# A change to a kernel

A Trainium2 kernel in Tile. Each change is traced through the code before it is run; then its result is given, and at the end why.

## The inputs

From the reference program:

~~~python
D_MODEL = 1024
BATCH = 1
SEQ = 512
DEPTH = 1
PLE_DIM = 256
NORM_EPS = 1e-6
DA_HEADS = 4
DA_HEAD_DIM = 64
DA_V_DIM = 2 * DA_HEAD_DIM
DA_QK = DA_HEADS * 2 * DA_HEAD_DIM
DA_WIDTH = DA_HEADS * DA_V_DIM
DA_IN_WIDTH = 2 * DA_QK + DA_WIDTH
ROPE_THETA = 500000.0
ROT_DIM = DA_HEAD_DIM // 4
Q_BLOCK = 128
RW_HEAD = 64
RW_WIDTH = D_MODEL - DA_WIDTH
RW_HEADS = RW_WIDTH // RW_HEAD
DECAY_LORA = 64
AAA_LORA = 64
GATE_LORA = 128
RW_IN_WIDTH = 3 * RW_WIDTH + DECAY_LORA + AAA_LORA + GATE_LORA
RW_GN_EPS = 64e-5
IN_WIDTH = DA_IN_WIDTH + RW_IN_WIDTH
PEER_HEADS = 8
N_KEYS = 128
N_EXPERTS = N_KEYS * N_KEYS
PEER_TOPK = 16
PEER_QDIM = 256
PEER_HALF = PEER_QDIM // 2
TOKEN_BLOCK = 128
kernel_name = "hymba_diffattn_rwkv7_peer_block"
~~~

The reference program's inputs, by name, type and shape:

~~~text
x: float32 [1, 512, 1024]
p: float32 [1, 1, 512, 256]
positions: int32 [1, 512]
norm_mix_g: float32 [1, 1024]
w_in: float32 [1, 1024, 3328]
lam_q1: float32 [1, 64]
lam_k1: float32 [1, 64]
lam_q2: float32 [1, 64]
lam_k2: float32 [1, 64]
da_subln_g: float32 [1, 128]
rw_mu: float32 [1, 1792]
rw_w0: float32 [1, 512]
rw_w_up: float32 [1, 64, 512]
rw_a0: float32 [1, 512]
rw_a_up: float32 [1, 64, 512]
rw_g_up: float32 [1, 128, 512]
rw_k_k: float32 [1, 512]
rw_k_a: float32 [1, 512]
rw_r_k: float32 [1, 8, 64]
rw_ln_g: float32 [1, 512]
rw_ln_b: float32 [1, 512]
w_out: float32 [1, 1024, 1024]
norm_ffn_g: float32 [1, 1024]
peer_w_q: float32 [1, 1024, 2048]
peer_sub_keys: float32 [1, 8, 2, 128, 128]
peer_u: float32 [1, 16384, 1024]
peer_v: float32 [1, 16384, 1024]
norm_ple_g: float32 [1, 1024]
ple_gate_w: float32 [1, 1024, 1024]
ple_proj_w: float32 [1, 256, 1024]
norm_final_g: float32 [1024]
~~~

## The kernel

This version passes the check below. Parts that the changes do not touch are left out, as marked.

~~~python
import math
from contextlib import ExitStack
import numpy as np
import concourse.bass as bass
import concourse.tile as tile
from concourse import mybir
F32 = mybir.dt.float32
F32R = mybir.dt.float32r
F16 = mybir.dt.float16
I32 = mybir.dt.int32
U32 = mybir.dt.uint32
AF = mybir.ActivationFunctionType
OP = mybir.AluOpType
AX = mybir.AxisListType
PSUM = bass.MemoryType.PSUM
T = 512
D = 1024
NB = 4
KC = 8
RW0 = 1536
LORA0 = 3072
NEG = -3.0e38
EPS = 1e-6
# ... lines 24 to 29 stand in the diff
    def __init__(self, tc, a, dbg=None):
        self.tc, self.nc, self.a = tc, tc.nc, a
        self.dbg = dbg or {}
        self.flip = 0
    def debug(self, name, src, dst=None):
        if name in self.dbg:
            self.nc.sync.dma_start(self.a[name] if dst is None else dst, src)
    def setup(self, base, wp):
        nc = self.nc
        self.wp = wp
        self.ident = base.tile([128, 128], F32, name="ident")
        nc.gpsimd.memset(self.ident, 1.0)
        nc.gpsimd.affine_select(self.ident, self.ident, pattern=[[1, 128]], base=0, channel_multiplier=-1,
                                compare_op=OP.is_equal, fill=0.0)
        self.eps = base.tile([128, 1], F32, name="eps")
        nc.vector.memset(self.eps, EPS)
    def pool(self, ctx, name, bufs=1, **kw):
        if kw.get("space") != bass.MemoryType.DRAM:
            kw["reuse_waits"] = "tile"
        return ctx.enter_context(self.tc.tile_pool(name=name, bufs=bufs, **kw))
    def load_bcast(self, pool, name, n, **kw):
        t = pool.tile([128, n], F32, name="b_" + name, **kw)
        self.nc.sync.dma_start(t, bcast_row(self.a[name], n))
        return t
    def rsqrt(self, pool, x, cols, name):
# ... lines 55 to 57 left out
        bits = pool.tile([128, cols], I32, name=name + "i")
        nc.vector.tensor_scalar(bits, x.bitcast(I32), 1, None, op0=OP.logical_shift_right)
        guess = pool.tile([128, cols], I32, name=name)
        nc.vector.tensor_scalar(guess, bits, -1.0, float(0x5F3759DF), op0=OP.mult, op1=OP.add)
        y, t = guess.bitcast(F32), bits.bitcast(F32)
        for _ in range(3):
            nc.vector.tensor_tensor(t, y, half, op=OP.mult)
            nc.vector.tensor_tensor(t, t, y, op=OP.mult)
            nc.vector.scalar_tensor_tensor(y, t, 1.5, y, op0=OP.add, op1=OP.mult)
        return y
    def rstd(self, pool, ss, n, eps, cols=1, name="rs"):
        r = pool.tile([128, cols], F32, name=name + "m")
        self.nc.vector.tensor_scalar(r, ss, 1.0 / n, eps, op0=OP.mult, op1=OP.add)
        return self.rsqrt(pool, r, cols, name)
    def behind(self, i, first):
        self.tc.add_manual_dep(i.ins, first.ins.name, mybir.DependencyInfo(
            mybir.DependencyClass.NoSync, mybir.DependencyReason.DATA), reason="order")
    def squares(self, scr, h, ss):
        self.behind(self.nc.scalar.activation(scr, h, AF.Square, accum_out=ss), self.last_hi)
    def rms(self, r, ss):
# ... lines 78 to 95 stand in the diff
        for k0 in range(0, nk, 4):
            kn = min(4, nk - k0)
            ps = psum.tile([128, 4, 128], F32, name="tps", tag=tag)
            for k in range(kn):
                nc.tensor.transpose(ps[:, k, :], xn[:, (k0 + k) * 128:(k0 + k + 1) * 128], self.ident)
# ... lines 101 to 107 stand in the diff
        self.nc.sync.dma_start(raw[:, :n] if len(src.shape) == 2 else
                               raw[:, :n].rearrange("p (k n) -> p k n", k=src.shape[1]), src)
        return raw[:, :n]
    def halves_of(self, n):
        whi = self.wp.tile([128, D], F32R, name="whi", tag="hi", bufs=2)
        wlo = self.wp.tile([128, D], F32R, name="wlo", tag="lo", bufs=2)
        return whi[:, :n], wlo[:, :n]
    def halves(self, raw, eng=None):
        whi, wlo = self.halves_of(raw.shape[1])
        self.split(whi, wlo, raw, eng)
        return whi, wlo
    def stream(self, w, c0, n, nk=KC, eng=None, g=None):
        for k in range(0, nk, 2):
            raw = self.fetch(w[k * 128:(k + 2) * 128, c0:c0 + n].rearrange("(k p) n -> p k n", k=2))
# ... lines 122 to 128 stand in the diff
                    self.split(hi[:, s], lo[:, s], raw[:, s], eng, g[:, k + j:k + j + 1])
                yield k + j, hi[:, s], lo[:, s]
    def proj(self, psum, hi, lo, w, c0, n, consume, nk=KC, eng=None, g=None, midway=None):
        nc = self.nc
        accs = [psum.tile([128, 512], F32, name=f"acc{b}", tag="acc", bufs=4) for b in range(NB)]
        for k, whi, wlo in self.stream(w, c0, n, nk, eng, g):
            if midway and k == nk // 2:
                midway()
            for b in range(NB):
                s = slice(b * 128, b * 128 + 128)
                o = accs[b][:, :n]
                nc.tensor.matmul(o, hi[:, k, s], whi, start=(k == 0), stop=False)
                nc.tensor.matmul(o, hi[:, k, s], wlo, start=False, stop=False)
                nc.tensor.matmul(o, lo[:, k, s], whi, start=False, stop=(k == nk - 1))
        for b in range(NB):
            consume(b, accs[b][:, :n])
    def resident(self, pool, w, ks, eng=None, g=None):
        out = []
# ... lines 147 to 153 stand in the diff
            self.split(hi, lo, raw, eng[k % len(eng)] if eng else None, None if g is None else g[:, k:k + 1])
            out.append((hi, lo))
        return out
    def proj_block(self, psum, hi, lo, w, consume, bufs=4):
        nc = self.nc
        for e in range(2):
            d = slice(512 * e, 512 * e + 512)
            o = psum.tile([128, 512], F32, name="accr", tag="acc", bufs=bufs)
            for k, (whi, wlo) in enumerate(w):
                nc.tensor.matmul(o, hi[:, k], whi[:, d], start=(k == 0), stop=False)
                nc.tensor.matmul(o, hi[:, k], wlo[:, d], start=False, stop=False)
                nc.tensor.matmul(o, lo[:, k], whi[:, d], start=False, stop=(k == len(w) - 1))
# ... lines 166 to 220 left out
    def lambdas(self, pool):
        nc, a = self.nc, self.a
        lam = pool.tile([128, 4, 64], F32, name="lam")
        for i, nme in enumerate(("lam_q1", "lam_k1", "lam_q2", "lam_k2")):
# ... lines 225 to 233 left out
        nc.vector.tensor_scalar(self.nlam, self.nlam, -LAM_INIT, None, op0=OP.add)
    def rope_tables(self, pool, tmp):
        nc, a = self.nc, self.a
        n = NB * 8
        pi32 = tmp.tile([128, NB], I32, name="pi32")
# ... lines 239 to 251 left out
        def parts(v, bits, k=3):
            out, rest = [], v
            for i in range(k - 1):
                m, ex = math.frexp(rest)
                q = math.ldexp(round(math.ldexp(m, bits)), ex - bits)
                out.append(q)
                rest -= q
            out.append(float(np.float32(rest)))
# ... lines 260 to 262 left out
        def reduce(y, name):
            q = f(name + "q")
            nc.vector.tensor_scalar(q, y, 1.0 / (2 * math.pi), MAGIC, op0=OP.mult, op1=OP.add)
            nc.vector.tensor_scalar(q, q, MAGIC, None, op0=OP.subtract)
            for c in P:
                nc.vector.scalar_tensor_tensor(y, q, -c, y, op0=OP.mult, op1=OP.add)
        def high(y, step, name):
            h = f(name)
            m = MAGIC * step
            nc.vector.tensor_scalar(h, y, m, None, op0=OP.add)
            nc.vector.tensor_scalar(h, h, m, None, op0=OP.subtract)
# ... lines 274 to 278 left out
        for step, nme in ((2.0 ** 20, "h2"), (2.0 ** 9, "h1")):
            h = high(x0, step, nme)
            c = parts(math.remainder(step, 2 * math.pi), 12)
            y = f(nme + "y")
            nc.vector.tensor_scalar(y, h, c[0] / step, None, op0=OP.mult)
            reduce(y, nme)
            for cc in c[1:]:
                nc.vector.scalar_tensor_tensor(y, h, cc / step, y, op0=OP.mult, op1=OP.add)
            terms.append(y)
# ... lines 288 to 295 left out
        nc.scalar.activation(self.sin.rearrange("p b j -> p (b j)"), x0, AF.Sin)
        w = f("xw")
        nc.vector.tensor_scalar(x0, x0, math.pi / 2, None, op0=OP.add)
        nc.vector.tensor_scalar(w, x0, math.pi, -2 * math.pi, op0=OP.is_gt, op1=OP.mult)
        nc.vector.tensor_add(x0, x0, w)
# ... lines 301 to 307 stand in the diff
        nc = self.nc
        zs = {}
        zt = {}
        mu = self.p2("mu")
        nc.sync.dma_start(mu[:, :n], bcast_row(self.a["rw_mu"][:, g0:g0 + n], n))
        def consume(b, ps):
            z = self.p2("z")
            zt[b] = z
            nc.scalar.activation(z[:, :n], ps, AF.Copy, scale=rs[:, b:b + 1])
            zp = self.p2("zp")
# ... lines 318 to 322 left out
            nc.gpsimd.tensor_tensor(zp[:, :n], zp[:, :n], z[:, :n], op=OP.subtract)
            nc.gpsimd.tensor_tensor(zp[:, :n], zp[:, :n], mu[:, :n], op=OP.mult)
            o = alloc()
            nc.gpsimd.tensor_tensor(o, z[:, :n], zp[:, :n], op=OP.add)
            zs[b] = o
        return zs, consume
    def rw_keys(self, k):
        nc, sm, p2 = self.nc, self.small, self.p2
        kk = p2("kk")
        self.behind(nc.vector.tensor_mul(kk, k, self.k_k), self.last_lo)
        sq = p2("ksq")
        self.behind(nc.scalar.activation(sq, kk, AF.Square), self.last_hi)
        nr = sm.tile([128, 8], F32, name="knr")
        nc.vector.tensor_reduce(nr, sq.rearrange("p (h i) -> p h i", h=8), axis=AX.X, op=OP.add)
# ... lines 337 to 341 left out
    def rw_prepare(self, b, psum, r, k, v, kk, lx, st):
        nc = self.nc
        ident, sm, p2, p4 = self.ident, self.small, self.p2, self.p4
# ... lines 345 to 354 left out
        st["lg"] = sm.tile([128, 128], F32, name="lg", bufs=NB)
# ... lines 356 to 358 left out
        sw = p2("sw")
# ... lines 360 to 362 left out
        aa = p2("aa")
# ... lines 364 to 366 left out
        e_in, e_inv, e_ex, e_end = p2("e_in"), p2("e_inv"), p2("e_ex"), p2("e_end")
        nc.vector.scalar_tensor_tensor(e_ex, sw, EXPH, pc, op0=OP.mult, op1=OP.add)
        nc.scalar.activation(e_in, pc, AF.Exp)
        nc.scalar.activation(e_inv, pc, AF.Exp, scale=-1.0)
# ... lines 371 to 377 left out
        st["pc"] = sm.tile([128, 4, 4], F32, name="pcc", bufs=NB)
        nc.scalar.activation(st["pc"], pp, AF.Exp)
        yield
        ka = p2("ka")
        nc.vector.scalar_tensor_tensor(ka, aa, 1.0, self.k_a, op0=OP.subtract, op1=OP.mult)
        k2 = k
        nc.vector.scalar_tensor_tensor(k2, ka, 1.0, k, op0=OP.add, op1=OP.mult)
        bon = p2("bon")
        nc.gpsimd.tensor_tensor(bon, r, k2, op=OP.mult)
        nc.gpsimd.tensor_tensor(bon, bon, self.r_k, op=OP.mult)
        st["bonus"] = sm.tile([128, 8], F32, name="bonus", bufs=NB)
# ... lines 389 to 400 left out
        be, kt = aa, k2
# ... lines 402 to 407 left out
        for src, dst in ((be, bet), (al, art[:, :, 0, :]), (rt, art[:, :, 1, :]), (kt, ktt)):
# ... lines 409 to 442 left out
        for x, dram in ((aak, self.d_xg[b][:, 512:1024]), (ark, self.d_yk[b])):
            pg = psum.tile([128, 8, 64], F32, name="pg", tag="mm")
# ... lines 445 to 466 left out
    def rw_solved(self, b, st, post, psum):
# ... lines 468 to 470 left out
        for c in range(4):
            q = slice(32 * c, 32 * c + 32)
            td = self.td[b // 2]
            src = bass.AP(tensor=td.tensor, offset=td.offset + (b % 2 * 32 + c * 8) * 1024,
# ... lines 475 to 554 left out
            py = psum.tile([128, 4, 64], F32, name="py", tag="mm")
# ... lines 556 to 565 left out
                    nc.tensor.matmul(py[q, m, :], st["rp"][o, m, q], s[o, m, :], start=False,
                                     stop=(m == 3), skip_group_check=True)
# ... lines 568 to 603 left out
    def da_block(self, b, qT, kT, vs, psum, out):
# ... lines 605 to 608 left out
        for h in range(4):
# ... lines 610 to 623 left out
            nc.vector.scalar_tensor_tensor(p[0][:, :nk], p[1][:, :nk], st[:, 3:4], p[0][:, :nk], op0=OP.mult,
                                           op1=OP.add)
# ... lines 626 to 631 left out
            nc.scalar.activation(ah[:, :b + 1, :], pt[:, :b + 1, :], AF.Copy)
            av.append(ah)
            yield
        po = psum.tile([128, 4, 128], F32, name="po", tag="acc", bufs=4)
# ... lines 636 to 640 left out
        sq = self.p2("osq", [128, 4, 128])
        nc.scalar.activation(sq, po, AF.Square)
        nc.vector.tensor_reduce(ss, sq, axis=AX.X, op=OP.add)
# ... lines 644 to 647 left out
    def mixers(self, ocat_pool, psum):
        tc, nc, a = self.tc, self.nc, self.a
        w = a["w_in"]
        with ExitStack() as ctx:
            dram = self.pool(ctx, "mx_dram", space=bass.MemoryType.DRAM)
# ... lines 653 to 657 left out
            cpool = self.pool(ctx, "mx_const")
            self.small = self.pool(ctx, "mx_small", 2)
# ... lines 660 to 662 left out
            lo = act.tile([128, KC, T], F32R, name="ulo")
# ... lines 664 to 666 left out
            self.pages = self.pool(ctx, "mx_pages")
            xs = []
            for b in range(NB):
                xs.append(self.p4("x"))
                nc.sync.dma_start(xs[b], a["x"][b * 128:b * 128 + 128, :])
                self.transpose_split(psum, xs[b], hi, lo, b * 128, tag="mm")
# ... lines 673 to 678 left out
            p2, p4 = self.p2, self.p4
            zs = {}
            for tag, c0, n in (("k", 512, 512), ("l", 1536, 256), ("r", 0, 512), ("v", 1024, 512)):
                z, consume = self.shift_group(rs, (lambda: self.small.tile([128, 256], F32, name="zsl", bufs=NB))
                                              if tag == "l" else (lambda: p2("zs")), c0, n)
                self.proj(psum, hi, lo, w, RW0 + c0, n, consume, g=g, midway=None if zs else row_scales)
                zs[tag] = z
                if tag == "r":
                    kks = [self.rw_keys(zs["k"][b]) for b in range(NB)]
# ... lines 688 to 690 left out
            def eat_q(b, ps):
                z = p2("z")
                nc.scalar.activation(z, ps, AF.Copy, scale=rs[:, b:b + 1])
                qT[b] = p2("qT", [128, 4, 128])
                self.da_prepare(b, z, qT[b], psum)
            def eat_k(b, ps):
                z = p2("z")
                nc.scalar.activation(z, ps, AF.Copy, scale=rs[:, b:b + 1])
                self.da_prepare(b, z, kT, psum)
            def eat_v(b, ps):
                vs[b] = p2("dav")
# ... lines 702 to 713 stand in the diff
            post = self.pool(ctx, "mx_post", side="right")
            self.late_consts(cpool)
            def rw():
                s = None
                for b in range(NB):
                    self.rw_solved(b, sts[b], post, psum)
                    yield
                    yield from self.rw_states(b, sts[b], s, psum)
                    s = sts[b]["after"]
                    self.rw_out(b, sts[b], psum, ocat[b][:, 512:1024])
                    yield
            def da():
                for b in range(NB):
                    yield from self.da_block(b, qT[b], kT, vs, psum, ocat[b][:, 0:512])
# ... lines 728 to 742 stand in the diff
        with ExitStack() as ctx:
            act = self.pool(ctx, "op_act")
            w = self.resident(act, a["w_out"], range(2), (nc.vector, nc.gpsimd))
            for b in range(NB):
                nc.sync.dma_start(h[b], a["x"][b * 128:b * 128 + 128, :])
            for b in range(NB):
                hi, lo = first if b == 0 else (act.tile([128, KC, 128], F32R, name=f"o{x}{b}") for x in ("hi", "lo"))
                self.transpose_split(psum, ocat[b][:, 0:512], hi, lo, tag="mm")
                self.transpose_split(psum, ocat[b][:, 512:1024], hi, lo, k_to=4, tag="mm")
                if b == 0:
                    w += self.resident(act, a["w_out"], range(2, KC), (nc.vector, nc.gpsimd))
                def eat(e, ps):
                    d = slice(512 * e, 512 * e + 512)
                    nc.vector.tensor_tensor(h[b][:, d], ps, h[b][:, d], op=OP.add)
                    scr = act.tile([128, 512], F32, name="sqo", bufs=2)
                    nc.scalar.activation(scr, h[b][:, d], AF.Square, accum_out=ss[:, b, e:e + 1])
                self.proj_block(psum, hi, lo, w, eat)
    def top16(self, tmp, src, n, vals, idx):
        nc = self.nc
        nc.vector.max(vals[:, 0:8], src)
        nc.vector.max_index(idx[:, 0:8], vals[:, 0:8], src)
        rest = tmp.tile([128, n], F32, name=f"rest{n}", bufs=2)
        nc.vector.match_replace(rest, vals[:, 0:8], src, NEG)
        nc.vector.max(vals[:, 8:16], rest)
        nc.vector.max_index(idx[:, 8:16], vals[:, 8:16], rest)
    def retrieve(self, hi, lo, pool):
# ... lines 769 to 772 left out
        for i in range(8):
            runs.append((i, 1, 16 // (i + 1), n))
            n += 16 // (i + 1)
        runs.append((8, 8, 1, n))
        n += 8
        with ExitStack() as ctx:
            qp = self.pool(ctx, "q_t", 2)
            tmp = self.pool(ctx, "q_tmp", 2)
            sc = self.pool(ctx, "q_sc", 2, space=PSUM)
            keys = qp.tile([128, 16, 128], F32, name="keys", bufs=1)
            nc.sync.dma_start(keys, a["sub_keys"])
            num = qp.tile([128, n, 16], F16, name="num", bufs=1)
            nc.gpsimd.iota(num, pattern=[[1, n], [0, 16]], base=0, channel_multiplier=0,
                           allow_small_or_imprecise_dtypes=True)
            with ExitStack() as c2:
                psum = self.pool(c2, "q_psum", 4, space=PSUM)
                for cg in range(4):
                    accs = [psum.tile([128, 512], F32, name=f"accq{j}", tag="acc") for j in range(4)]
                    for k, whi, wlo in self.stream(a["peer_w_q"], cg * 512, 512, eng=nc.gpsimd if cg else nc.vector):
                        for j in range(4):
                            q = slice(j * 128, j * 128 + 128)
                            nc.tensor.matmul(accs[j], whi[:, q], hi[:, k, :], start=(k == 0), stop=False)
                            nc.tensor.matmul(accs[j], whi[:, q], lo[:, k, :], start=False, stop=False)
                            nc.tensor.matmul(accs[j], wlo[:, q], hi[:, k, :], start=False, stop=(k == KC - 1))
                    qT = qp.tile([128, 4, T], F32, name="qTp")
                    for j in range(4):
                        nc.scalar.activation(qT[:, j, :], accs[j], AF.Copy)
# ... lines 800 to 805 left out
            for b in (1, 2, 3, 0):
# ... lines 807 to 809 left out
                nc.vector.tensor_tensor(g, g, mx[:, :, None].to_broadcast([128, 8, 16]), op=OP.subtract)
                nc.scalar.activation(g, g, AF.Exp)
                sm = tmp.tile([128, 8], F32, name="gsm")
                nc.vector.tensor_reduce(sm, g, axis=AX.X, op=OP.add)
# ... lines 814 to 816 left out
    def pick(self, b, cg, ps, tmp, num, n, runs, ids, best):
# ... lines 818 to 823 left out
        nc.vector.tensor_scalar(sf[:, :, 0, :], si[:, :, 0, :], float(NKEY), None, op0=OP.mult)
# ... lines 825 to 827 left out
        for i, ni, nj, at in runs:
            m = max(ni, nj)
            nc.vector.tensor_tensor(cand[:, :, at:at + m], sv[:, :, 0, i:i + ni].to_broadcast([128, 2, m]),
                                    sv[:, :, 1, 0:nj].to_broadcast([128, 2, m]), op=OP.add)
            for h in range(2):
# ... lines 833 to 835 left out
                nc.scalar.activation(cid[:, h, at:at + m], sf[:, h, many, at2:at2 + m], AF.Identity,
# ... lines 837 to 840 left out
        p16 = tmp.tile([128, 2, 16], F16, name="p16")
        nc.vector.tensor_copy(p16, pos)
        oh = tmp.tile([128, 2, n, 16], F16, name="oh1")
        for j in range(2):
            nc.vector.tensor_tensor(oh[:, j], num, p16[:, j, None, :].to_broadcast([128, n, 16]), op=OP.is_equal)
        for j in range(2):
            sel = tmp.tile([128, n, 16], F32, name="sel")
            nc.gpsimd.tensor_tensor(sel, oh[:, j], cid[:, j, :, None].to_broadcast([128, n, 16]), op=OP.mult)
            nc.vector.tensor_reduce(ids[b][:, 2 * cg + j, :], sel.rearrange("p c k -> p k c"), axis=AX.X, op=OP.add)
    def peer(self, acc0, hdram, rp, hi, lo, xn0, u2, close):
# ... lines 851 to 865 stand in the diff
                src = a["peer_uT"][c].rearrange("p k j -> p (k j)") if kind == "H" else \
                    a["peer_v"][c * 128:c * 128 + 128, :]
# ... lines 868 to 875 stand in the diff
                    s = slice(k * 128, k * 128 + 128)
# ... lines 877 to 886 stand in the diff
                else:
# ... lines 888 to 894 stand in the diff
                ticks += [("H", n), ("V", n - 1)]
            ticks.append(("V", NKEY - 1))
            ctx_a = ExitStack()
            ps_h = self.pool(ctx_a, "pe_psH", 2, space=PSUM)
            ids, gate = self.retrieve(*u2)
            close()
            for i in range(3):
                fetch(ticks[i])
# ... lines 903 to 916 stand in the diff
            ghi = cst.tile([128, NT], F16, name="ghi")
            glo = cst.tile([128, NT], F16, name="glo")
            iot = cst.tile([128, 128, TB], F16, name="iot")
            nc.gpsimd.iota(iot, pattern=[[1, 128], [0, TB]], base=0, channel_multiplier=0,
                           allow_small_or_imprecise_dtypes=True)
            idx = cst.tile([128, 128], I32, name="idx")
            hid0 = cst.tile([128, 128], F32, name="hid0")
            for b in range(1, NB):
                s = slice((b - 1) * 128, b * 128)
# ... lines 926 to 932 stand in the diff
                nc.vector.tensor_copy(ij[:, :, s], it[:, 1:3])
                nc.vector.tensor_scalar(ghi[:, s], pt[:, 1, :], GS, None, op0=OP.mult)
                nc.vector.scalar_tensor_tensor(glo[:, s], pt[:, 1, :], GS, ghi[:, s], op0=OP.mult, op1=OP.subtract)
            nc.vector.tensor_copy(idx, ids[0].rearrange(flat))
# ... lines 937 to 973 stand in the diff
                    s = slice(b * 128, b * 128 + 128)
                    if c == 0:
                        for e in range(2):
                            outs[b, e] = psum.tile([128, 512], F32, name=f"po{b}{e}")
                    for lhs, rhs in ((chi, vhi), (chi, vlo), (clo, vhi)):
                        for e in range(2):
# ... lines 980 to 985 stand in the diff
                queue += [("U", k) for k in range(hh * 16, hh * 16 + 16)]
                queue.append(("G", hh))
                queue += [("V", k) for k in range(hh * 16, hh * 16 + 16)]
            rows = {}
            state = {"issued": 0, "used": 0}
            def issue(upto):
                while state["issued"] < min(upto, len(queue)):
                    kind, k = queue[state["issued"]]
                    state["issued"] += 1
                    if kind == "G":
                        continue
                    row = rp.tile([128, D], F32, name="row", bufs=ROWS)
                    nc.gpsimd.indirect_dma_start(out=row, out_offset=None, in_=a["peer_u" if kind == "U" else "peer_v"],
                                                 in_offset=bass.IndirectOffsetOnAxis(ap=idx[:, k:k + 1], axis=0))
                    rows[kind, k] = row
            def use():
# ... lines 1002 to 1008 stand in the diff
                    nc.vector.scalar_tensor_tensor(row, row, 1.0, xn0, op0=OP.mult, op1=OP.mult,
                                                   accum_out=hid0[:, k:k + 1])
                elif kind == "V":
                    row = rows.pop((kind, k))
                    nc.vector.scalar_tensor_tensor(acc0, row, hid0[:, k:k + 1], acc0, op0=OP.mult, op1=OP.add)
                else:
                    s = slice(k * 16, k * 16 + 16)
# ... lines 1016 to 1035 stand in the diff
                        fetch(ticks[i + 3])
                    else:
# ... lines 1038 to 1060 stand in the diff
                    for e in range(2):
                        d = slice(512 * e, 512 * e + 512)
                        nc.vector.tensor_tensor(res[b][:, d], outs[b, e], res[b][:, d], op=OP.add)
        return res
    def ple_proj(self, tmp, psum, pd):
        nc, a = self.nc, self.a
        phi = tmp.tile([128, 2, T], F32R, name="phi", bufs=1)
        plo = tmp.tile([128, 2, T], F32R, name="plo", bufs=1)
        pr = tmp.tile([128, 2, T], F32, name="praw", bufs=1)
        nc.sync.dma_start(pr, a["pT"].rearrange("(k p) t -> p k t", k=2))
        self.split(phi, plo, pr, nc.gpsimd)
        w = [self.halves(self.fetch(a["ple_proj_w"][k * 128:(k + 1) * 128, :]), nc.gpsimd) for k in range(2)]
        for b in range(NB):
            pp = tmp.tile([128, D], F32, name="pp")
            def eat(e, ps):
                nc.scalar.activation(pp[:, 512 * e:512 * e + 512], ps, AF.Copy)
            s = slice(b * 128, b * 128 + 128)
            self.proj_block(psum, phi[:, :, s], plo[:, :, s], w, eat, bufs=2)
            nc.sync.dma_start(pd[b], pp)
    def tail(self, h, pd):
        nc, a = self.nc, self.a
        with ExitStack() as ctx:
            act = self.pool(ctx, "t_act")
            tmp = self.pool(ctx, "t_tmp", 2)
            psum = self.pool(ctx, "t_psum", 2, space=PSUM)
            g = act.tile([128, KC], F32, name="g_ple")
            nc.sync.dma_start(g, a["norm_ple_gT"])
            hs = [[act.tile([128, KC, 128], F32R, name=f"t{x}{b}") for x in ("hi", "lo")] for b in range(NB)]
            w = self.resident(act, a["ple_gate_w"], range(KC), (nc.vector,), g)
            gf = self.load_bcast(act, "norm_final_g", D)
            pp = [act.tile([128, D], F32, name=f"pp{b}") for b in range(NB)]
# ... lines 1092 to 1096 left out
            for b in range(NB):
                ssb = tmp.tile([128, 1], F32, name="ss")
                self.squares(tmp.tile([128, D], F32, name="sqs"), h[b], ssb)
                self.rms(rs[:, b:b + 1], ssb)
            for b in range(NB):
                ss = tmp.tile([128, 2], F32, name="ssf")
                def eat(e, ps):
                    d = slice(512 * e, 512 * e + 512)
                    sg = tmp.tile([128, 512], F32, name="psg")
                    nc.scalar.activation(sg, ps, AF.Sigmoid, scale=rs[:, b:b + 1])
# ... lines 1107 to 1112 left out
                r = self.rstd(tmp, r, D, EPS, name="fin")
                for e in range(2):
                    d = slice(512 * e, 512 * e + 512)
# ... lines 1116 to 1118 left out
    def build(self):
        nc, a = self.nc, self.a
        with ExitStack() as ctx:
            base = self.pool(ctx, "base")
            self.setup(base, self.pool(ctx, "weights"))
            octx = ExitStack()
            class Late:
                pool = None
                def tile(s, *args, **kw):
                    s.pool = s.pool or self.pool(octx, "ocat", side="right")
                    return s.pool.tile(*args, **kw)
# ... lines 1130 to 1133 left out
            hp = self.pool(ctx, "h")
            h = [hp.tile([128, D], F32, name="h0")]
# ... lines 1136 to 1138 left out
            h += [hx.tile([128, D], F32, name=f"h{b}") for b in range(1, NB)]
# ... lines 1140 to 1148 left out
            with ExitStack() as c2:
# ... lines 1150 to 1156 left out
                lo = qp.tile([128, KC, T], F32R, name="u2lo")
# ... lines 1158 to 1222 left out
~~~

## The check

Each version is built for the chip and then run in the instruction-level simulator with its race detector on. The run must end, and the outputs must be finite and agree with the reference within bounds. A version can fail by a data race, a semaphore race, a deadlock, NaN or inf, wrong values, a read of memory that it has not written, or a refusal by the build. The simulator fills memory that was never written with NaN and refuses most reads of bytes that still belong to an earlier tile. Tile gives a tile its slot at its first write; tiles of one tag take their slots in the order in which the code first writes them, while other ready work may be reordered; a deadlock over slots is found when the kernel is built. The race detector takes semaphore waits and drains, with what follows from them, as order. Queue order serves between TensorE's matmuls and transposes, except in the row-tile case below; on another engine it does not order a compute instruction's write after an earlier compute instruction's read, whatever the distance. It also counts as data races, when nothing orders them, two engines on one PSUM bank and 32-partition quadrant, reads included; two matmuls from different row tiles of one tiling mode into one bank and quadrant; and two Pool instructions in which different Q7 cores both read or both write the same 16 partitions, the cores being counted from each operand's start partition. A wait on an engine's compute instruction covers its earlier compute instructions. Most reads of SBUF or PSUM bytes last written under another tensor's name are refused, padding included.

## Change 1, to the kernel above

~~~diff
--- before.py
+++ after.py
@@ -24,6 +24,11 @@
 LAM_INIT = 0.8 - 0.6 * math.exp(-0.3 * 0)
 EXPH = math.exp(-0.5)
 NKEY = 128
+PREPARE = (0, "q", 1, 2, "k", 3, "v")
+PACE = (0, 0, 1, 4)
+STEPS = 4
+DA0 = (3, (2,))
+DA1 = (1, (0,))
 def bcast_row(ap, n):
     return bass.AP(tensor=ap.tensor, offset=ap.offset, ap=[[0, 128], [1, n]])
 class Kernel:
@@ -78,18 +83,21 @@
         nc = self.nc
         nc.scalar.activation(r, ss, AF.Sqrt, bias=self.eps, scale=1.0 / D)
         nc.vector.reciprocal(r, r)
-    def split(self, hi, lo, src, eng=None, g=None):
+    def split_later(self, hi, lo, src, eng=None, g=None):
         nc = self.nc
         eng = eng or nc.vector
         if g is not None and eng is nc.gpsimd:
             eng.tensor_scalar(src, src, g, None, op0=OP.mult)
             g = None
-        if g is None:
-            self.last_hi = nc.scalar.activation(hi, src, AF.Copy)
-            self.last_lo = eng.tensor_tensor(lo, src, hi.bitcast(F32), op=OP.subtract)
-        else:
-            self.last_hi = nc.scalar.activation(hi, src, AF.Copy, scale=g)
-            self.last_lo = eng.scalar_tensor_tensor(lo, src, g, hi.bitcast(F32), op0=OP.mult, op1=OP.subtract)
+        self.last_hi = nc.scalar.activation(hi, src, AF.Copy, **({} if g is None else {"scale": g}))
+        def rest():
+            if g is None:
+                self.last_lo = eng.tensor_tensor(lo, src, hi.bitcast(F32), op=OP.subtract)
+            else:
+                self.last_lo = eng.scalar_tensor_tensor(lo, src, g, hi.bitcast(F32), op0=OP.mult, op1=OP.subtract)
+        return rest
+    def split(self, *args, **kw):
+        self.split_later(*args, **kw)()
     def transpose_split(self, psum, xn, hi, lo, t0=0, k_to=0, tag="tp"):
         nc = self.nc
         nk = xn.shape[1] // 128
@@ -101,7 +109,7 @@
             d = slice(k_to + k0, k_to + k0 + kn)
             self.split(hi[:, d, t0:t0 + 128], lo[:, d, t0:t0 + 128], ps[:, :kn, :])
     def fetch(self, src, pattern=None):
-        raw = self.wp.tile([128, D], F32, name="wraw", tag="raw", bufs=4)
+        raw = self.wp.tile([128, D], F32, name="wraw", tag="raw", bufs=3)
         n = 1
         for x in src.shape[1:]:
             n *= x
@@ -122,7 +130,7 @@
             if g is None:
                 hi, lo = self.halves(raw, eng)
             else:
-                hi, lo = self.halves_of(2 * n)
+                hi, lo = self.halves_of(raw.shape[1])
             for j in range(2):
                 s = slice(j * n, (j + 1) * n)
                 if g is not None:
@@ -147,7 +155,7 @@
         for k in ks:
             raw = self.fetch(w[k * 128:(k + 1) * 128, :])
             if k < 2:
-                hi, lo = self.halves_of(D)
+                hi, lo = self.halves_of(raw.shape[1])
             else:
                 hi = pool.tile([128, D], F32R, name=f"rhi{k}")
                 lo = pool.tile([128, D], F32R, name=f"rlo{k}")
@@ -301,7 +309,7 @@
         nc.vector.tensor_scalar(x0, x0, lim, -lim, op0=OP.min, op1=OP.max)
         nc.scalar.activation(self.cos.rearrange("p b j -> p (b j)"), x0, AF.Sin)
     def p2(self, name, shape=(128, 512), dt=F32):
-        return self.pages.tile(list(shape), dt, name=name, tag="p2", bufs=30)
+        return self.pages.tile(list(shape), dt, name=name, tag="p2", bufs=32)
     def p4(self, name, shape=(128, 1024), dt=F32):
         return self.pages.tile(list(shape), dt, name=name, tag="p4", bufs=12)
     def shift_group(self, rs, alloc, g0, n):
@@ -702,12 +710,15 @@
                 nc.scalar.activation(vs[b], ps, AF.Copy, scale=rs[:, b:b + 1])
             sts = [{} for b in range(NB)]
             solve = self.rw_solve(0)
-            for b in range(NB):
-                for i, _ in enumerate(self.rw_prepare(b, psum, zs["r"][b], zs["k"][b], zs["v"][b], kks[b], zs["l"][b], sts[b])):
-                    for _ in range((0, 0, 1, 3)[b]):
-                        next(solve, None)
-                if b < 3:
-                    self.proj(psum, hi, lo, w, 512 * b, 512, (eat_q, eat_k, eat_v)[b], g=g)
+            for step in PREPARE:
+                if isinstance(step, int):
+                    b = step
+                    for _ in self.rw_prepare(b, psum, zs["r"][b], zs["k"][b], zs["v"][b], kks[b], zs["l"][b], sts[b]):
+                        for _ in range(PACE[b]):
+                            next(solve, None)
+                else:
+                    i = "qkv".index(step)
+                    self.proj(psum, hi, lo, w, 512 * i, 512, (eat_q, eat_k, eat_v)[i], g=g)
             c1.close()
             ocat = [ocat_pool.tile([128, D], F32, name=f"ocat{b}") for b in range(NB)]
             ocat_pool.first = [ocat_pool.tile([128, KC, 128], F32R, name=f"o{x}0") for x in ("hi", "lo")]
@@ -728,15 +739,17 @@
             for _ in solve:
                 pass
             solve, rw, da = self.rw_solve(1), rw(), da()
-            for i in range(11):
-                for _ in range(3):
+            for i in range(-(-31 // STEPS)):
+                for _ in range(STEPS):
                     next(solve, None)
                 next(rw, None)
-                if i % 2:
+                if i % DA0[0] in DA0[1]:
                     next(da, None)
-            for g in (rw, da):
-                for _ in g:
-                    pass
+            for i, _ in enumerate(rw):
+                if i % DA1[0] in DA1[1]:
+                    next(da, None)
+            for _ in da:
+                pass
             return ocat
     def out_proj(self, ocat, first, h, ss, psum):
         nc, a = self.nc, self.a
@@ -851,15 +864,18 @@
         tc, nc, a = self.tc, self.nc, self.a
         NT = T - 128
         GS = 2.0 ** 14
-        SUB, GRP, TB, AHEAD, ROWS = 8, 32, 16, 36, 5
-        NSUB = GRP // SUB
+        GRP, TB, AHEAD, ROWS = 64, 8, 42, 4
+        PRE = 18
+        PR = 4
+        PT = PR * NT // GRP
+        PAGE = PR * NT
         NQ = NT // TB
         flat = "p h k -> p (h k)"
         with ExitStack() as ctx:
             dram = self.pool(ctx, "pe_dram", space=bass.MemoryType.DRAM)
             wp = self.wp
             cst, slots, cp, gp = [None] * 4
-            gt, outs, weights, cs = {}, {}, {}, {}
+            outs, weights, cs = {}, {}, {}
             ahead = [dram.tile([128, NT], F32, name=f"ahead{n}") for n in range(AHEAD)]
             def fetch(tick):
                 kind, c = tick
@@ -868,8 +884,11 @@
                 weights[tick] = self.fetch(src)
             def halves(tick):
                 kind, c = tick
-                weights[tick] = self.halves(weights[tick], nc.gpsimd if kind == "H" or c < AHEAD - 1 else nc.vector)
-            def hidden(c, psum):
+                raw = weights[tick]
+                weights[tick] = self.halves_of(raw.shape[1])
+                return self.split_later(*weights[tick], raw,
+                                        nc.gpsimd if kind == "H" or c < AHEAD - 1 else nc.vector)
+            def hidden(c, psum, among=()):
                 whi, wlo = weights.pop(("H", c))
                 ps = psum.tile([128, NT], F32, name="phid", tag="hid")
                 for k in range(KC):
@@ -877,10 +896,12 @@
                     nc.tensor.matmul(ps, whi[:, s], hi[:, k, :], start=(k == 0), stop=False)
                     nc.tensor.matmul(ps, whi[:, s], lo[:, k, :], start=False, stop=False)
                     nc.tensor.matmul(ps, wlo[:, s], hi[:, k, :], start=False, stop=(k == KC - 1))
+                    if k % 3 == 0 and k // 3 < len(among):
+                        among[k // 3]()
                 if c < AHEAD:
                     g = rp.tile([128, D], F32, name="row", bufs=ROWS)[:, :NT]
                 else:
-                    g = cp.tile([128, NT], F32, name="gelu", bufs=4)
+                    g = cp.tile([128, NT], F32, name="gelu", bufs=3)
                 nc.scalar.activation(g, ps, AF.Gelu)
                 if c < AHEAD:
                     nc.sync.dma_start(ahead[c], g)
@@ -888,7 +909,7 @@
                     cs[c] = g
             def recall(c):
                 if c < AHEAD:
-                    cs[c] = cp.tile([128, NT], F32, name="gelu", bufs=4)
+                    cs[c] = cp.tile([128, NT], F32, name="gelu", bufs=3)
                     nc.sync.dma_start(cs[c], ahead[c])
             ticks = [("H", n) for n in range(AHEAD)] + [("V", n) for n in range(AHEAD - 1)]
             for n in range(AHEAD, NKEY):
@@ -903,14 +924,16 @@
             def run_ahead(upto):
                 for i in range(nahead[0], upto):
                     fetch(ticks[i + 3])
-                    halves(ticks[i])
+                    halves(ticks[i])()
                     hidden(ticks[i][1], ps_h)
                 nahead[0] = max(nahead[0], upto)
             nahead = [0]
-            run_ahead(AHEAD // 2)
+            run_ahead(PRE)
             ps_a = self.pool(ctx_a, "pe_psA", 3, space=PSUM)
             cst = self.pool(ctx, "pe_c")
-            slots = self.pool(ctx, "pe_slots", 7)
+            gates = self.pool(ctx, "pe_gates").tile([128, PAGE + GRP * NT], F32, name="gates")
+            first = gates[:, PAGE:].rearrange("p (i t) -> p i t", i=GRP)
+            second = gates[:, :GRP * NT].rearrange("p (m i t) -> p i m t", i=GRP, t=PT)
             cp = self.pool(ctx, "pe_cc", 2)
             gp = self.pool(ctx, "pe_g", 2)
             ij = cst.tile([128, 2, NT], F16, name="ij")
@@ -926,7 +949,8 @@
                 pt = ps_a.tile([128, 2, 128], F32, name="ptg", tag="g")
                 for i, src in enumerate((ids[b], gate[b])):
                     nc.tensor.transpose(pt[:, i, :], src.rearrange(flat), self.ident)
-                it = gp.tile([128, 3, 128], I32, name="it", bufs=1)
+                it = rp.tile([128, D], F32, name="row", bufs=ROWS)[:, :NT].bitcast(I32)
+                it = it.rearrange("p (x t) -> p x t", x=3)
                 nc.vector.tensor_copy(it[:, 0], pt[:, 0, :])
                 nc.vector.tensor_scalar(it[:, 1], it[:, 0], 7, None, op0=OP.logical_shift_right)
                 nc.vector.tensor_scalar(it[:, 2], it[:, 0], 127, None, op0=OP.bitwise_and)
@@ -937,37 +961,38 @@
             iT, jT = ij[:, 0], ij[:, 1]
             def gate_hot(grp, q):
                 jj = gp.tile([128, 128, TB], F16, name="jj")
-                oh = gp.tile([128, GRP, TB], F16, name="oh", bufs=1)
                 gi = gp.tile([128, 2, GRP, TB], F16, name="gi")
                 i0 = grp * GRP
                 s = slice(q * TB, q * TB + TB)
                 def spread(v, n):
                     return v[:, None, s].to_broadcast([128, n, TB])
                 nc.vector.tensor_tensor(jj, iot, spread(jT, 128), op=OP.is_equal)
-                nc.vector.tensor_tensor(oh, iot[:, i0:i0 + GRP, :], spread(iT, GRP), op=OP.is_equal)
-                nc.vector.tensor_tensor(gi[:, 0], oh, spread(ghi, GRP), op=OP.mult)
-                nc.vector.tensor_tensor(gi[:, 1], oh, spread(glo, GRP), op=OP.mult)
-                return grp, q, jj, gi
-            def gate_dense(grp, q, jj, gi, psum):
-                ps = psum.tile([128, TB, GRP], F32, name="pg", tag="g")
-                s = slice(q * TB, q * TB + TB)
-                for t in range(TB):
-                    nc.tensor.matmul(ps[:, t, :], jj[:, :, t], gi[:, 0, :, t], start=True, stop=False)
-                    nc.tensor.matmul(ps[:, t, :], jj[:, :, t], gi[:, 1, :, t], start=False, stop=True)
-                for g in range(NSUB):
-                    k = grp * NSUB + g
-                    if q == 0:
-                        gt[k] = slots.tile([128, SUB, NT], F32, name="gates")
-                    nc.scalar.activation(gt[k][:, :, s], ps[:, :, g * SUB:(g + 1) * SUB].rearrange("p t i -> p i t"),
-                                         AF.Copy, scale=1.0 / GS)
+                nc.vector.tensor_tensor(gi[:, 1], iot[:, i0:i0 + GRP, :], spread(iT, GRP), op=OP.is_equal)
+                nc.vector.tensor_tensor(gi[:, 0], gi[:, 1], spread(ghi, GRP), op=OP.mult)
+                nc.vector.tensor_tensor(gi[:, 1], gi[:, 1], spread(glo, GRP), op=OP.mult)
+                return [(grp, q * TB + t, t, jj, gi) for t in range(0, TB, 4)]
+            def gate_dense(grp, at, t0, jj, gi, psum):
+                ps = psum.tile([128, 4, 2, GRP], F32, name="pg", tag="g")
+                for t in range(4):
+                    nc.tensor.matmul(ps[:, t], jj[:, :, t0 + t], gi[:, :, :, t0 + t], start=True, stop=True)
+                o = second[:, :, at // PT, at % PT:at % PT + 4] if grp else first[:, :, at:at + 4]
+                nc.scalar.activation(o, ps[:, :, 0, :].rearrange("p t i -> p i t"), AF.Copy)
+                nc.vector.tensor_tensor(o, ps[:, :, 1, :].rearrange("p t i -> p i t"), o, op=OP.add)
             def weigh(c):
                 g = cs.pop(c)
-                nc.vector.tensor_tensor(g, g, gt[c // SUB][:, c % SUB, :], op=OP.mult)
+                if c < GRP:
+                    nc.vector.tensor_tensor(g, g, first[:, c], op=OP.mult)
+                else:
+                    gm = g.rearrange("p (m t) -> p m t", t=PT)
+                    nc.vector.tensor_tensor(gm, gm, second[:, c - GRP], op=OP.mult)
+                cs[c] = g
+            def weighed(c):
+                g = cs[c]
                 chi = cp.tile([128, NT], F32R, name="chi")
                 clo = cp.tile([128, NT], F32R, name="clo")
-                self.split(chi, clo, g)
+                self.split(chi, clo, g, g=1.0 / GS)
                 cs[c] = chi, clo
-            def combine(c, psum):
+            def combine(c, psum, among=()):
                 vhi, vlo = weights.pop(("V", c))
                 chi, clo = cs.pop(c)
                 for b in range(NB - 1):
@@ -980,6 +1005,8 @@
                             nc.tensor.matmul(outs[b, e], lhs[:, s], rhs[:, 512 * e:512 * e + 512],
                                              start=(c == 0 and rhs is vhi and lhs is chi),
                                              stop=(c == NKEY - 1 and lhs is clo))
+                    if b < len(among):
+                        among[b]()
             g0 = gate[0].rearrange(flat)
             queue = []
             for hh in range(8):
@@ -1002,7 +1029,7 @@
                 if state["used"] >= len(queue):
                     return
                 kind, k = queue[state["used"]]
-                issue(state["used"] + ROWS)
+                issue(state["used"] + 1)
                 state["used"] += 1
                 if kind == "U":
                     row = rows.pop((kind, k))
@@ -1016,20 +1043,21 @@
                     nc.scalar.activation(hid0[:, s], hid0[:, s], AF.Gelu)
                     nc.vector.tensor_mul(hid0[:, s], hid0[:, s], g0[:, s])
             plan = {n: [] for n in range(NKEY)}
-            for g in range(1, NKEY // GRP):
-                n0, n1 = (g - 1) * GRP + 9, g * GRP - 2
-                for q in range(NQ):
-                    plan[n0 + q * (n1 - n0) // NQ].append((g, q))
             for q in range(NQ):
-                gate_dense(*gate_hot(0, q), ps_a)
-                run_ahead(AHEAD // 2 + (q + 1) * (AHEAD // 2) // NQ)
+                m, j = divmod(q * TB, PT)
+                plan[max(0, m * PR - 1) + j // TB].append((1, q))
+            for q in range(NQ):
+                for x in gate_hot(0, q):
+                    gate_dense(*x, ps_a)
+                run_ahead(PRE + (q + 1) * (AHEAD - PRE) // NQ)
             ctx_a.close()
             with tc.tile_pool(name="pe_psB", bufs=1, space=PSUM, reuse_waits="tile") as ph, tc.manual_schedule():
                 hot, res = [], []
                 for c in range(3):
                     recall(c)
-                halves(ticks[AHEAD])
+                halves(ticks[AHEAD])()
                 weigh(0)
+                weighed(0)
                 for i in range(AHEAD, len(ticks)):
                     kind, n = ticks[i]
                     if i + 3 < len(ticks):
@@ -1038,23 +1066,35 @@
                         r = rp.tile([128, D], F32, name="row", bufs=ROWS)
                         nc.sync.dma_start(r, hdram[len(res)])
                         res.append(r)
+                    ready, hot = [lambda x=x: gate_dense(*x, ph) for x in hot], []
                     if i + 1 < len(ticks):
-                        halves(ticks[i + 1])
-                    ready, hot = hot, []
+                        rest = halves(ticks[i + 1])
+                    else:
+                        def rest():
+                            pass
                     if kind == "H":
-                        hidden(n, ph)
+                        issue(state["used"] + ROWS)
+                        hidden(n, ph, ready)
+                        rest()
                         use()
-                        use()
+                        if n > GRP or n % 2:
+                            use()
                     else:
+                        rest()
+                        if n:
+                            issue(state["used"] + ROWS)
                         recall(n + 3)
-                        combine(n, ph)
                         if n + 1 < NKEY:
                             weigh(n + 1)
-                        hot = [gate_hot(*x) for x in plan[n]]
-                        for _ in range(0 if hot and n < AHEAD - 1 else 1):
+                        for x in plan[n]:
+                            hot.extend(gate_hot(*x))
+                        if n >= AHEAD - 1:
                             use()
-                    for x in ready:
-                        gate_dense(*x, ph)
+                        if n + 1 < NKEY:
+                            weighed(n + 1)
+                        combine(n, ph, ready)
+                        if n < AHEAD - 1 and n % 2 and n > 1:
+                            use()
                 while state["used"] < len(queue):
                     use()
                 for b in range(NB - 1):
~~~

### Trace

1. Hunks in order:
   - Constants `PREPARE`, `PACE`, `STEPS`, `DA0`, `DA1` are added.
   - `split` becomes `split_later` (ACT now, subtract later) plus a wrapper.
   - Tag `raw` goes from 4 to 3 slots.
   - `halves_of` takes `raw.shape[1]` in two places.
   - Tag `p2` goes from 30 to 32 slots.
   - The mixers' prepare/projection order changes, and so does the rw/da/solve interleave.
   - `peer` gets GRP 64, TB 8, AHEAD 42 and ROWS 4.
   - One `gates` tile with overlapping views `first` and `second` replaces the slots.
   - `gelu` goes from 4 to 3 slots, and `it` moves into a `row` tile.
   - `gate_dense` is rewritten on one PSUM bank.
   - `weigh`/`weighed` are split, `issue` and `use` are re-paced, and `among` callbacks are added.

2. `split_later`. `rest` closes over `g`, `eng`, `src`, `hi`, `lo`. The `g = None` for Pool is set before `rest` runs, so Pool's pre-scale is not applied twice. The wrapper calls `rest` at once, so `last_hi` and `last_lo` stay defined for `behind`. `raw.shape[1]` is 2n in `stream` and D in `resident`, the old values. This closes.

3. `raw` with three slots. `run_ahead` issues `fetch(ticks[i + 3])` before `halves(ticks[i])`. At i=0, raws 0, 1, 2 are live and raw 3 has no slot. Does that lock? This part is outside `manual_schedule`. `halves(0)` needs only raw 0 and hi/lo slots, so it is ready work that may go ahead and release raw 0. First writes within the tag still come in order. Inside the manual part, iteration i starts with raw i already halved (its `rest` ran in iteration i-1). Raws i+1 and i+2 are live and i+3 takes the third slot. At entry, `halves(ticks[AHEAD])()` precedes `fetch(ticks[45])`. No cycle.

4. Mixers. PREPARE keeps 0, 1 before 2, 3, and PACE advances `rw_solve(0)` only during blocks 2 and 3, as before. Solve(1) now gets 8*4 = 32 calls against 33 before; the 31 in the code gives its length. `rw` gets 8 calls beside it instead of 11, so block 2's solution is asked for no earlier relative to solve(1). `da` is then interleaved with the rest of `rw` and exhausted. Could `p2` run out? The lines that define all live pages are left out. The printed lines add two slots, and moving "v" behind block 3 delays the `dav` pages. No failure follows from what is printed.

5. SBUF total in `peer`. Old slots: 7*8*384*4 = 86016 bytes. New gates: (1536 + 24576)*4 = 104448, or +18432. Savings:
   - `iot`: 2048
   - `jj`: 2*2048 = 4096
   - `oh`: 1024
   - `it`: 1536
   - one `gelu`: 1536
   - one `raw`: 4096
   - one `row`: 4096

   `gi` stays at 2048 per slot. The savings sum to 18432, so the total is unchanged. In the mixers, raw -4096 meets p2 +4096, also even.

6. Overlay of `first` and `second`. PT = 4*384/64 = 24, so `second` has 16 pages of 1536 columns. Page m covers columns 1536m to 1536m+1535. `first` row c starts at 1536+384c, so page m lies over rows 4m-4 to 4m-1, and page 0 over none. Is any row overwritten before it is weighed?
   - The plan puts page m, from m=1 on, at ticks 4m-1, 4m, 4m+1, and dense work runs one tick later.
   - For m=1, hot work falls at V3 and dense at V4, while `weigh(3)` ran at V2.
   - For m=8, hot work starts at V31 and `weigh(31)` ran at V30.
   - For m=15, hot work falls at V59 to V61; rows 56 to 59 are weighed by V58.

   `weigh(64)` runs at V63, after the last dense work in H63. The bytes belong to one tile, so Tile's access history orders the ACT write after the DVE read. Every element of `second` is written: 48 q times two quads of four tokens.

7. Indices. `at % PT` is a multiple of 4, at most 20, so the slice stays inside 24. `second[:, :, m, a:a+4]` is [128,64,4], matching `p i t`. `gm` and `second[:, c - GRP]` are both [128,16,24]. The `it` view is 384 words as 3 by 128.

8. PSUM. `pg` is 4*2*64 = 512 fp32, one bank. Each matmul writes 128 columns with start and stop both true. The Trainium skill's PSUM page says `first_mm` clears the bank's bits but not its data, so four non-accumulating groups coexist. ACT reads half 0 into `o`; the DVE add reads half 1 and `o`. Could the two engines meet in the bank? The add needs `o` from the ACT copy, so it starts after it. It has one PSUM input, which is legal. The next `pg` waits for both readers. Bank count in `pe_psB`: six `po`, one `phid`, one `pg` make 8.

9. In-place `gi[:, 1]`. It is written as the one-hot, read for `gi[:, 0]`, then multiplied in place elementwise, all tracked. Each q's two dense quads use the same jj and gi; two slots suffice because hot(n) is consumed in the next tick. `among` holds two callbacks: k=0 and 3 in `hidden`, b=0 and 1 in `combine`. None is dropped.

10. `gelu` and `chi` slots in manual order. Recalls fill 0, 1, 2, and `weighed(0)` is the last reader of 0 before V0 recalls 3. V1 recalls 4 after `weighed(1)`. V38 recalls 41; H42 makes 42 when all the earlier ones are consumed. `weighed(n+1)` precedes `combine(n)`, so chi n and n+1 are live in two slots, and chi n-1 ended in V(n-1). hi/lo hold ticks i and i+1 in two slots. All close.

11. `row` slots. `issue(used + ROWS)` leaves at most four unread rows. The danger is the final `r` tiles, which also take rows. The queue has 8*33 = 264 entries. Uses before H127:
    - V3 to V39 odd: 19
    - V40: 1
    - H42 to H64: 12 + 22 = 34
    - H65 to H126: 124
    - V41 to V125: 85

    The sum is 263. At H127 the first `r` sits beside one unread row, already issued, and that row is used there. V126 and V127 add the other two `r` tiles: three live of four. No lock.

12. Scaling. Gates now carry GS = 2^14, and `split(chi, clo, g, g=1.0 / GS)` removes it in both halves, an exact power of two. `start` for `po` still falls on c=0's first product.

13. Forecast: no fault was met. The riskiest access is ACT's write of `second` over weighed `first` rows. It closes on `max(0, m * PR - 1)` together with the dependency inside one tile. What remains is page pressure in the mixers, whose lines are left out. The forecast is a pass.

Verdict before the run: it passes the check (chance of passing: 77 in 100).

### Result

The version passed the check.

## Why change 1 passed

A near version deadlocked:

~~~text
DeadlockException: Deadlock detected!
Tile wraw_9111 (needed by I-9112, InstDMACopy from kernel.py::108) is waiting for a slot of tag 'raw' of pool 'weights' (bufs=5); all of that tag's slots are held by wraw_8852, wraw_8906, wraw_8948, wraw_8998, wraw_9054.
Tile pg_9041 (needed by I-9042, InstMatmult from kernel.py::960) is waiting for a slot of tag 'g' of pool 'pe_psB' (bufs=1); all of that tag's slots are held by pg_9028.
Tile jj_9016 (needed by I-9018, InstTensorTensor from kernel.py::952) is waiting for a slot of tag 'jj' (without tag= or offset=, a tile's tag is its name) of pool 'pe_g' (bufs=2); all of that tag's slots are held by jj_8960, jj_9010.
[cut]
~~~

From that version to this one (the hunks that bear on the fault; 16 others are left out):

~~~diff
--- before.py
+++ after.py
@@ -986,6 +1006,6 @@
                                              start=(c == 0 and rhs is vhi and lhs is chi),
                                              stop=(c == NKEY - 1 and lhs is clo))
-                    if b < len(ready):
-                        gate_dense(*ready[b], psum)
+                    if b < len(among):
+                        among[b]()
             g0 = gate[0].rearrange(flat)
             queue = []
@@ -1026,5 +1046,5 @@
             for q in range(NQ):
                 m, j = divmod(q * TB, PT)
-                plan[max(0, m * PR - 2) + j // TB].append((1, q))
+                plan[max(0, m * PR - 1) + j // TB].append((1, q))
             for q in range(NQ):
                 for x in gate_hot(0, q):
@@ -1046,18 +1067,32 @@
                         nc.sync.dma_start(r, hdram[len(res)])
                         res.append(r)
+                    ready, hot = [lambda x=x: gate_dense(*x, ph) for x in hot], []
                     if i + 1 < len(ticks):
-                        halves(ticks[i + 1])
-                    ready, hot = hot, []
+                        rest = halves(ticks[i + 1])
+                    else:
+                        def rest():
+                            pass
                     if kind == "H":
+                        issue(state["used"] + ROWS)
                         hidden(n, ph, ready)
+                        rest()
                         use()
-                        use()
+                        if n > GRP or n % 2:
+                            use()
                     else:
+                        rest()
+                        if n:
+                            issue(state["used"] + ROWS)
                         recall(n + 3)
                         if n + 1 < NKEY:
                             weigh(n + 1)
-                        hot = [y for x in plan[n] for y in gate_hot(*x)]
+                        for x in plan[n]:
+                            hot.extend(gate_hot(*x))
+                        if n >= AHEAD - 1:
+                            use()
+                        if n + 1 < NKEY:
+                            weighed(n + 1)
                         combine(n, ph, ready)
-                        for _ in range(0 if hot and n < AHEAD - 1 else 1):
+                        if n < AHEAD - 1 and n % 2 and n > 1:
                             use()
                 while state["used"] < len(queue):
~~~

The easiest place to break is the two-slot tag `jj`. In a V tick that directly follows another V tick, `gate_hot` writes a new `jj` before `combine(n, ph, ready)` reads the previous tick's, so there is room for one q per tick. The line that keeps this is `plan[max(0, m * PR - 1) + j // TB].append((1, q))`: page 0 takes ticks 0, 1, 2, page 1 takes 3, 4, 5, and page 2 takes 7, 8, 9. No tick is shared.

The near version had `m * PR - 2`. Page 1 then took 2, 3, 4, and tick 2 received q=2 and q=3. At V2, q=1's `jj` was still unread, so a third `jj` was needed. That fits the message: jj_9016 waits while jj_8960 (likely q=1) and jj_9010 (likely q=2) hold both slots.

jj_8960 is released only after its second quad's matmuls, likely I-9042. Those wait for pg_9028, the single `pg` slot. That slot is freed by the DVE add in `gate_dense`, which is traced after `gate_hot` on the same engine, under `manual_schedule`. The cycle closes there. The wait for `raw` is likely only the backlog behind it.

The rule, from the task's statement on tiles and the message, is that a slot wait that only work held behind the waiting write can end, here by `manual_schedule`, is refused by the build.

On a chip. No chip run of this version is shown, and a pass in the simulator leaves that open.

The trace in hindsight. Steps 6 and 9 decided it: step 6 gives "ticks 4m-1, 4m, 4m+1", and step 9 closes the `jj` slots. Step 9's "two slots suffice because hot(n) is consumed in the next tick" does not count q per tick; the near version also consumed in the next tick and locked.

Step 11 is false in "V40: 1": 40 is even and below `AHEAD - 1` = 41, so V40 uses none. "The sum is 263" should be 262 (19 + 34 + 124 + 85). "One unread row" should be two; with the first `r` that is three of four slots, so its conclusion stands.

Step 4 rested on left-out lines and guessed that 31 is the solve's length. The pass settles its doubt about `p2` pages for this build.

To carry over. When a tick plan feeds a tag with few slots inside a manual schedule, list the entries per tick at the first page boundaries, and count the tiles live before the consumer traced later in the same tick.
